# A change to a kernel

A Trainium2 kernel in Tile for eight cores. Each change is traced through the code before it is run; then its result is given, and at the end why.

## The reference

~~~python
import jax, jax.numpy as jnp
from jax import lax
import numpy as np
D_MODEL = 1024
BATCH = 1
SEQ = 1024
DEPTH = 1
CHUNK = 64
D_RNN = 1280
N_LRU_BLOCKS = 16
LRU_BLOCK = D_RNN // N_LRU_BLOCKS
CONV_WIDTH = 4
LRU_C = 8.0
N_HEADS = 16
N_KV_HEADS = 4
HEAD_DIM = 64
Q_GROUP = N_HEADS // N_KV_HEADS
WINDOW = 128
WINDOW_CHUNKS = WINDOW // CHUNK
D_ATTN = N_HEADS * HEAD_DIM
D_KV = N_KV_HEADS * HEAD_DIM
D_FF = ((-(-8 * D_MODEL // 3)) + 255) // 256 * 256
RMS_EPS = 1e-6
IN_SPLITS = [D_RNN, D_RNN, D_ATTN, D_KV, D_KV, D_MODEL, D_MODEL]
D_IN = sum(IN_SPLITS)
kernel_name = "hybrid_rglru_swa_sink_alibi_sandwich"
def rms_norm(x, g):
    xf = x.astype(jnp.float32)
    y = xf * lax.rsqrt(jnp.mean(xf * xf, axis=-1, keepdims=True) + RMS_EPS)
    return (y * g.astype(jnp.float32)).astype(x.dtype)
def _lru_combine(left, right):
    a_l, b_l = left
    a_r, b_r = right
    return a_l * a_r, a_r * b_l + b_r
def rg_lru_branch(u, conv_w, conv_b, w_rg, b_rg, w_ig, b_ig, lru_lambda):
    B, S, _ = u.shape
    u = lax.conv_general_dilated(
        u, conv_w[:, None, :].astype(u.dtype), window_strides=(1,),
        padding=[(CONV_WIDTH - 1, 0)], dimension_numbers=("NWC", "WIO", "NWC"),
        feature_group_count=D_RNN) + conv_b
    ub = u.reshape(B, S, N_LRU_BLOCKS, LRU_BLOCK)
    r = jax.nn.sigmoid(jnp.einsum("bsnc,ncd->bsnd", ub, w_rg).reshape(B, S, D_RNN) + b_rg)
    i = jax.nn.sigmoid(jnp.einsum("bsnc,ncd->bsnd", ub, w_ig).reshape(B, S, D_RNN) + b_ig)
    log_a = -LRU_C * r.astype(jnp.float32) * jax.nn.softplus(-lru_lambda.astype(jnp.float32))
    a = jnp.exp(log_a)
    b = jnp.sqrt(-jnp.expm1(2.0 * log_a)) * (i * u).astype(jnp.float32)
    _, h = lax.associative_scan(_lru_combine, (a, b), axis=1)
    return h.astype(u.dtype)
def _shift_chunks(t, s):
    if s == 0:
        return t
    pad = [(0, 0), (s, 0)] + [(0, 0)] * (t.ndim - 2)
    return jnp.pad(t, pad)[:, : t.shape[1]]
def sliding_window_sink_attention(q, k, v, attn_sinks):
    B, S, _ = q.shape
    NC = S // CHUNK
    KB = WINDOW_CHUNKS * CHUNK
    q = q.reshape(B, NC, CHUNK, N_KV_HEADS, Q_GROUP, HEAD_DIM)
    k = k.reshape(B, NC, CHUNK, N_KV_HEADS, HEAD_DIM)
    v = v.reshape(B, NC, CHUNK, N_KV_HEADS, HEAD_DIM)
    kb = jnp.concatenate([_shift_chunks(k, s) for s in reversed(range(WINDOW_CHUNKS))], axis=2)
    vb = jnp.concatenate([_shift_chunks(v, s) for s in reversed(range(WINDOW_CHUNKS))], axis=2)
    scale = HEAD_DIM ** -0.5
    scores = jnp.einsum("bcqkgd,bcskd->bckgqs", q, kb).astype(jnp.float32) * scale
    slopes = jnp.exp2(-8.0 * (jnp.arange(N_HEADS, dtype=jnp.float32) + 1.0) / N_HEADS)
    qi = jnp.arange(CHUNK)[:, None]
    kj = jnp.arange(KB)[None, :]
    dist = jnp.abs(qi + (WINDOW_CHUNKS - 1) * CHUNK - kj).astype(jnp.float32)
    alibi = (-slopes[:, None, None] * dist).reshape(N_KV_HEADS, Q_GROUP, CHUNK, KB)
    scores = scores + alibi
    src_chunk = jnp.arange(NC)[:, None] - (WINDOW_CHUNKS - 1) + kj // CHUNK
    valid = src_chunk >= 0
    scores = jnp.where(valid[None, :, None, None, None, :], scores, -jnp.inf)
    sink = jnp.broadcast_to(attn_sinks.astype(jnp.float32).reshape(1, 1, N_KV_HEADS, Q_GROUP, 1, 1),
                            scores.shape[:-1] + (1,))
    probs = jax.nn.softmax(jnp.concatenate([scores, sink], axis=-1), axis=-1)[..., :-1]
    out = jnp.einsum("bckgqs,bcskd->bcqkgd", probs.astype(v.dtype), vb)
    return out.reshape(B, S, D_ATTN)
def setup_float32(seed: int = 0) -> dict:
    key = jax.random.key(0)
    ks = jax.random.split(key, 24)
    f32 = jnp.float32
    L = DEPTH
    def nrm(k, shape, fan_in):
        return jax.random.normal(k, shape, f32) * (fan_in ** -0.5)
    def gain(k, shape):
        return 1.0 + 0.05 * jax.random.normal(k, shape, f32)
    u = jax.random.uniform(ks[9], (L, D_RNN), f32, 0.9, 0.999)
    a0 = u ** (1.0 / LRU_C)
    lru_lambda = jnp.log(a0) - jnp.log1p(-a0)
    return {
        "x": jax.random.normal(ks[0], (BATCH, SEQ, D_MODEL), f32),
        "norm_pre_mix": gain(ks[1], (L, D_MODEL)),
        "w_in": nrm(ks[2], (L, D_MODEL, D_IN), D_MODEL),
        "conv_w": nrm(ks[3], (L, CONV_WIDTH, D_RNN), CONV_WIDTH),
        "conv_b": 0.02 * jax.random.normal(ks[4], (L, D_RNN), f32),
        "w_rg": nrm(ks[5], (L, N_LRU_BLOCKS, LRU_BLOCK, LRU_BLOCK), LRU_BLOCK),
        "b_rg": 0.02 * jax.random.normal(ks[6], (L, D_RNN), f32),
        "w_ig": nrm(ks[7], (L, N_LRU_BLOCKS, LRU_BLOCK, LRU_BLOCK), LRU_BLOCK),
        "b_ig": 0.02 * jax.random.normal(ks[8], (L, D_RNN), f32),
        "lru_lambda": lru_lambda,
        "attn_sinks": 0.5 * jax.random.normal(ks[10], (L, N_HEADS), f32),
        "w_lru_br": nrm(ks[11], (L, D_RNN, D_MODEL), D_RNN),
        "w_attn_br": nrm(ks[12], (L, D_ATTN, D_MODEL), D_ATTN),
        "b_gate": 0.02 * jax.random.normal(ks[13], (L, 2 * D_MODEL), f32),
        "w_out": nrm(ks[14], (L, D_MODEL, D_MODEL), D_MODEL),
        "norm_post_mix": gain(ks[15], (L, D_MODEL)),
        "norm_pre_ffn": gain(ks[16], (L, D_MODEL)),
        "w_ffn_gate": nrm(ks[17], (L, D_MODEL, D_FF), D_MODEL),
        "w_ffn_up": nrm(ks[18], (L, D_MODEL, D_FF), D_MODEL),
        "w_ffn_down": nrm(ks[19], (L, D_FF, D_MODEL), D_FF),
        "norm_post_ffn": gain(ks[20], (L, D_MODEL)),
    }
def reference_float32(x, norm_pre_mix, w_in, conv_w, conv_b, w_rg, b_rg, w_ig, b_ig, lru_lambda,
              attn_sinks, w_lru_br, w_attn_br, b_gate, w_out, norm_post_mix,
              norm_pre_ffn, w_ffn_gate, w_ffn_up, w_ffn_down, norm_post_ffn):
    bounds = [0] + [int(c) for c in np.cumsum(IN_SPLITS)]
    for l in range(DEPTH):
        h = rms_norm(x, norm_pre_mix[l])
        proj = h @ w_in[l]
        lru_u, lru_y, q, k, v, g_lru_pre, g_attn_pre = [
            proj[..., bounds[j]:bounds[j + 1]] for j in range(len(IN_SPLITS))]
        g_lru = jax.nn.sigmoid(g_lru_pre + b_gate[l, :D_MODEL])
        g_attn = jax.nn.sigmoid(g_attn_pre + b_gate[l, D_MODEL:])
        lru_h = rg_lru_branch(lru_u, conv_w[l], conv_b[l], w_rg[l], b_rg[l],
                              w_ig[l], b_ig[l], lru_lambda[l])
        lru_out = lru_h * jax.nn.gelu(lru_y)
        attn_out = sliding_window_sink_attention(q, k, v, attn_sinks[l])
        merged = g_lru * (lru_out @ w_lru_br[l]) + g_attn * (attn_out @ w_attn_br[l])
        mix = merged @ w_out[l]
        x = x + rms_norm(mix, norm_post_mix[l])
        h = rms_norm(x, norm_pre_ffn[l])
        f = (jax.nn.silu(h @ w_ffn_gate[l]) * (h @ w_ffn_up[l])) @ w_ffn_down[l]
        x = x + rms_norm(f, norm_post_ffn[l])
    return x
_drawn_inputs = setup_float32
def setup_float32(seed=0):
    import zlib
    import numpy as np
    out = dict(_drawn_inputs(seed))
    spreads = {}
    factors = {'b_rg': 8.0, 'b_ig': 8.0, 'b_gate': 8.0}
    for name, (base, spread) in spreads.items():
        noise = np.random.default_rng([zlib.crc32(name.encode()), seed]).standard_normal(out[name].shape)
        drawn = base * np.exp(spread * noise) if base else spread * noise
        out[name] = __import__('jax').numpy.asarray(drawn.astype(out[name].dtype))
    for name, factor in factors.items():
        out[name] = (out[name] * factor).astype(out[name].dtype)
    return out
def setup_inputs():
    return {k: jnp.asarray(v).astype(jnp.bfloat16) for k, v in setup_float32(0).items()}
def reference(**inputs):
    out = reference_float32(**{k: v.astype(jnp.float32) for k, v in inputs.items()})
    return jax.tree.map(lambda v: v.astype(jnp.bfloat16), out)
~~~

## The kernel

This version passes the check below. Parts that the changes do not touch are left out, as marked.

~~~python
import numpy as np
import ml_dtypes
from concourse import mybir, bass
from concourse.libnrt import PhysicalAddress, logical_to_physical_core_id
from concourse.replica_groups import get_dma_mask_from_physical
F32 = mybir.dt.float32
BF = mybir.dt.bfloat16
ACT = mybir.ActivationFunctionType
ALU = mybir.AluOpType
AX = mybir.AxisListType
ALL = [list(range(8))]
CORES = ("core_a", "core_b", "hbm")
EPS = 1e-6
ENG = mybir.EngineType
def input_shard_spec():
    return {
        "x": (None, CORES, None),
        "conv_w": (None, None, CORES),
        "conv_b": (None, CORES),
        "b_rg": (None, CORES),
        "b_ig": (None, CORES),
        "lru_lambda": (None, CORES),
        "w_rg": (None, CORES, None, None),
        "w_ig": (None, CORES, None, None),
        "attn_sinks": (None, CORES),
    }
def kernel(tc, ins, outs):
    with tc.manual_schedule(engines={ENG.PE, ENG.Activation, ENG.DVE, ENG.SP, ENG.Pool}):
        body(tc, ins, outs)
def body(tc, ins, outs):
# ... lines 31 to 50 left out
    def sdma(dst, src, depth=4):
        i = nc.sync.dma_start(out=dst, in_=src)
        if len(stream) >= depth:
            tc.add_manual_dep(i.ins, stream[-depth].ins.name,
                              mybir.DependencyInfo(mybir.DependencyClass.Sync, mybir.DependencyReason.DATA), reason="pace")
        stream.append(i)
        return i
# ... lines 58 to 63 left out
    ):
        turn = {"big": 0, "sml": 0}
        def psbig(name):
            turn["big"] += 1
            return pp.tile([128, 1024], F32, name=name, offset=(turn["big"] - 1) % 3 * 4096)
        def psat(name, slot):
            return pp.tile([128, 1024], F32, name=name, offset=slot * 4096)
        def bank(name, b, shape=(128, 512), dt=F32):
            return pp.tile(list(shape), dt, name=name, offset=b * 2048)
        def psml(name, shape=(128, 512), dt=F32):
            turn["sml"] += 1
            return bank(name, 6 + turn["sml"] % 2, shape, dt)
        wph = tc.sbuf_pool(name="ph1", bufs=1)
        p1 = wph.__enter__()
        def t1_(name, shape, dt, **kw):
            return p1.tile(list(shape), dt, name=name, **kw)
        win = {}
        WN = {"u0": 128, "mix": 128, "q": 128, "y0": 128, "v": 64, "g0": 128, "g1": 128}
        for nm in ("u0", "mix", "q", "y0"):
            win[nm] = t1_("win_" + nm, (128, 8, WN[nm]), BF)
        hown = [t1_("hown%d" % a, (128, 2, 128), BF) for a in range(4)]
        acc0 = t1_("acc0", (128, 1024), F32, tag="acc", bufs=2)
        wgt = t1_("wgt", (128, 6, 128), BF)
        qT = t1_("qT", (64, 8, 2, 2, 64), BF)
        kT = t1_("kT", (64, 1024), BF)
        uc0, uc1 = t1_("uc0", (128, 1024), BF), t1_("uc1", (128, 1024), BF)
        tr0 = t1_("tr0", (128, 1024), F32)
        tri1 = t1_("tri1", (64, 1024), F32)
        gzt = t1_("gzt", (128, 2, 1024), BF, tag="sb", bufs=2)
        gz = [gzt[:, j, :] for j in range(2)]
        sb_0 = t1_("sb0", (128, 8, 128), F32, tag="sb", bufs=2)
        V1, V2 = t1_("V1", (128, 8, 64), BF), t1_("V2", (128, 9, 64), BF)
        ti0 = t1_("ti0", (128, 1024), BF)
        bb1 = t1_("bb1", (64, 1024), BF)
        a0 = t1_("a0", (128, 1024), F32)
        a1 = t1_("a1", (64, 1024), F32)
        y0, y1 = t1_("y0", (128, 1024), BF), t1_("y1", (64, 1024), BF)
        xo = cp.tile([128, 1024], BF, name="xo")
        nc.sync.dma_start(out=xo[:], in_=ins["x"][0, :, :])
        ident = cp.tile([128, 128], BF, name="ident")
        nc.scalar.dma_start(out=ident[:], in_=t_id[:, :])
        grow = cp.tile([8, 2, 128], BF, name="grow")
        nc.gpsimd.dma_start(out=grow[:, 0, :], in_=ins["norm_pre_mix"][0, :].rearrange("(k p) -> k p", p=128))
        nc.gpsimd.dma_start(out=grow[:, 1, :], in_=ins["norm_pre_ffn"][0, :].rearrange("(k p) -> k p", p=128))
        ones = cp.tile([128, 128], BF, name="ones")
        nc.gpsimd.memset(ones[:], 1.0)
        eps = cp.tile([128, 1], F32, name="eps")
        nc.vector.memset(eps[:], EPS)
        warm = cp.tile([128, 512], BF, name="warm")
        nc.vector.memset(warm[:], 0.0)
        for j in range(2):
            nc.vector.memset(gz[j], 0.0)
        nc.vector.memset(wgt[:], 0.0)
        nc.vector.memset(uc1[:], 0.0)
        dum = cp.tile([128, 1], F32, name="dum")
        def preload(func):
            nc.scalar.activation(dum[:], eps[:], func)
        preload(ACT.Sqrt)
        pid = nc.sync.partition_id()
        kvh = pid // 2
        for nm in ("v", "g0", "g1"):
            win[nm] = t1_("win_" + nm, (128, 8, WN[nm]), BF)
        def wld(nm, lo, n, start, eng=None):
            return (eng or nc.sync).dma_start(out=win[nm][:, :, lo:lo + n],
                                       in_=w_in[0, :, bass.ds(start, n)].rearrange("(k p) n -> p k n", p=128))
        wld("u0", 0, 128, pid * 160)
        wld("mix", 0, 32, pid * 160 + 1280 + 128)
        wld("mix", 32, 32, pid * 160 + 128)
        wld("mix", 64, 64, kvh * 64 + 3584)
        parf = cp.tile([128, 2, 8], F32, name="parf")
        nc.gpsimd.memset(parf[:], 0.0)
        prow = cp.tile([8, 160], BF, name="prow")
        nc.gpsimd.dma_start(out=prow[0:4, :], in_=ins["conv_w"][0, :, :])
        for j, nm in enumerate(["conv_b", "b_rg", "b_ig", "lru_lambda"]):
            nc.gpsimd.dma_start(out=prow[4 + j:5 + j, :], in_=ins[nm][0:1, :])
        sink = cp.tile([128, 1], BF, name="sink")
        def wgt_load(eng, g):
            w = ins[("w_rg", "w_ig")[g]]
            eng.dma_start(out=wgt[0:80, 2 * g, 0:80], in_=w[0, 0, :, :])
            eng.dma_start(out=wgt[80:128, 2 * g, 80:128], in_=w[0, 1, 0:48, 0:48])
            eng.dma_start(out=wgt[32:64, 2 * g + 1, 80:128], in_=w[0, 1, 48:80, 0:48])
            eng.dma_start(out=wgt[80:128, 4, 32 * g:32 * g + 32], in_=w[0, 1, 0:48, 48:80])
            eng.dma_start(out=wgt[32:64, 5, 32 * g:32 * g + 32], in_=w[0, 1, 48:80, 48:80])
        for j, nm in enumerate(("norm_post_mix", "norm_post_ffn")):
            nc.gpsimd.dma_start(out=gzt[0:1, j, :], in_=ins[nm][0:1, :])
        brow = cp.tile([2, 128], BF, name="brow")
        for j in range(2):
            nc.sync.dma_start(out=brow[j:j + 1, :], in_=ins["b_gate"][0:1, bass.ds(pid * 128 + j * 1024, 128)])
        nslope = cp.tile([128, 1], F32, name="nslope")
        nc.sync.dma_start(out=nslope[:], in_=t_slope[bass.ds(pid, 1), :].rearrange("a p -> p a"))
        erep = cp.tile([128, 128], BF, name="erep")
        nc.sync.dma_start(out=erep[:], in_=t_rep[bass.ds(pid, 1), :, :].rearrange("a p c -> (a p) c"))
        for h in range(2):
            nc.sync.dma_start(out=sink[h * 64:(h + 1) * 64, :], in_=ins["attn_sinks"][0:1, h:h + 1].broadcast_to([64, 1]))
        dst = cp.tile([128, 2, 128], F32, name="dst")
        def rstd_of(ssq, name, bias=None, pool=cp):
            sd = pool.tile([128, 1], F32, name=name + "_sd")
            nc.scalar.activation(sd[:], ssq, ACT.Sqrt, scale=1.0 / 1024.0, bias=(bias if bias is not None else eps[:, 0:1]))
            r = pool.tile([128, 1], F32, name=name + "_r")
            nc.vector.reciprocal(r[:], sd[:])
            return r
        junk = cp.tile([128, 1024], BF, name="junk")
        ssq = cp.tile([128, 2], F32, name="ssq")
        bsq = cp.tile([128, 1], F32, name="bsq")
        nc.vector.scalar_tensor_tensor(junk[:, 512:], xo[:, 512:], 1.0, xo[:, 512:], ALU.mult, ALU.mult, accum_out=ssq[:, 0:1])
        nc.scalar.activation(junk[:, 0:512], xo[:, 0:512], ACT.Square, accum_out=ssq[:, 1:2])
        nc.vector.tensor_scalar(bsq[:], ssq[:, 0:1], 1.0 / 1024.0, EPS, ALU.mult, ALU.add)
        rs = rstd_of(ssq[:, 1:2], "n1", bias=bsq[:, 0:1])
        nc.scalar.dma_start(out=dst[:], in_=t_dist[:, :, :])
# ... lines 173 to 179 left out
        gcol = cp.tile([128, 2, 8], BF, name="gcol")
        nc.vector.tensor_copy(gcol[:], gps[:])
        gmix, gpre = gcol[:, 0, :], gcol[:, 1, :]
        gcf = cp.tile([128, 8], F32, name="gcf")
        nc.gpsimd.tensor_copy(gcf[:], gpre)
        NQ = 4
        KQ = 8 // NQ
# ... lines 187 to 192 left out
        for a in range(NQ):
# ... lines 194 to 196 left out
            if a in (1, 3):
                nc.tensor.matmul(wup[:], lhsT=warm[:, 0:128], rhs=warm[:], start=True, stop=True)
            hlast = nc.vector.tensor_tensor(hown[a][:], pt[:], gmix[:, a * KQ:(a + 1) * KQ].unsqueeze(2).broadcast_to([128, KQ, 128]), ALU.mult)
            hT.append(p1.tile([128, 8, KQ, 128], BF, name="hT%d" % a))
        with tc.collective(replica_groups=ALL, shared_outs=[h[:] for h in hT], sems=NQ) as cc:
# ... lines 202 to 204 left out
            for a in range(NQ):
                cc.wait_inc(s[a], n[a], acquire=[hT[a][:]])
        prp = psml("prp", (128, 2, 8), BF)
        nc.tensor.transpose(prp[:, 0, :], prow[:, 0:128], ident[0:8, 0:8])
        nc.tensor.transpose(prp[0:64, 1, :], prow[:, 96:160], ident[0:8, 0:8])
        nc.vector.tensor_copy(parf[:, 0, :], prp[:, 0, :])
        nc.vector.tensor_copy(parf[32:64, 1, :], prp[32:64, 1, :])
        bgp = psml("bgp", (128, 2), BF)
        nc.tensor.transpose(bgp[:], brow[:], ident[0:2, 0:2])
        bgf = cp.tile([128, 2], F32, name="bgf")
        nc.vector.tensor_copy(bgf[:], bgp[:])
        sc = cp.tile([128, 2, 8], F32, name="sc")
        c2 = cp.tile([128, 2, 4], F32, name="c2")
        lo = cp.tile([64, 4], F32, name="lo")
        lam = parf[:, :, 7]
        nc.vector.tensor_scalar(sc[:, :, 0], lam, -1.0, None, ALU.mult)
        nc.vector.tensor_tensor(sc[:, :, 1], sc[:, :, 0], lam, ALU.max)
        nc.scalar.activation(sc[:, :, 2], sc[:, :, 1], ACT.Exp, scale=-1.0)
        nc.scalar.activation(sc[:, :, 3], sc[:, :, 2], ACT.Ln, bias=1.0)
        nc.vector.tensor_scalar(sc[:, :, 4], sc[:, :, 0], 0.0, None, ALU.max)
        nc.vector.tensor_tensor(sc[:, :, 5], sc[:, :, 4], sc[:, :, 3], ALU.add)
        nc.vector.tensor_scalar(c2[:, :, 0], sc[:, :, 5], 2.0, None, ALU.mult)
        nc.vector.tensor_scalar(c2[:, :, 1], sc[:, :, 5], -4.0, None, ALU.mult)
        nc.vector.tensor_scalar(c2[:, :, 2:4], parf[:, :, 5:7], 0.5, None, ALU.mult)
        nc.vector.tensor_copy(lo[0:32, 0:3], c2[32:64, 1, 0:3])
        nc.vector.tensor_copy(lo[32:64, 2:3], c2[32:64, 1, 3:4])
        sinkf = cp.tile([128, 1], F32, name="sinkf")
        nc.gpsimd.tensor_copy(sinkf[:], sink[:])
        bias = cp.tile([128, 2, 128], F32, name="bias")
        bias0 = cp.tile([128, 2, 128], F32, name="bias0")
        for b in (bias, bias0):
            nc.gpsimd.tensor_scalar(b[:], dst[:], nslope[:, 0:1], 1.0, ALU.mult, ALU.mult)
        nc.gpsimd.memset(bias0[:, 0, 64:128], -1e30)
        ls1 = p1.tile([128, 1024], BF, name="ls1")
        nc.gpsimd.memset(ls1[:], 0.0)
        nc.gpsimd.memset(V2[:, 0:1, :], 0.0)
        nc.gpsimd.memset(V2[:, 8:9, :], 0.0)
        qd = wld("q", 0, 128, pid * 128 + 2560)
        tc.add_manual_dep(qd.ins, hlast.ins.name, mybir.DependencyInfo(mybir.DependencyClass.Sync, mybir.DependencyReason.DATA), reason="behind the gather")
        wld("v", 0, 64, kvh * 64 + 3840)
        wld("y0", 0, 128, pid * 160 + 1280)
        wld("g0", 0, 128, pid * 128 + 4096)
        wld("g1", 0, 128, pid * 128 + 5120)
        wgt_load(nc.sync, 0)
        watt = wpd.tile([128, 8, 1024], BF, name="watt", offset=0)
        wl0 = wpd.tile([128, 8, 1024], BF, name="wl0", offset=16384)
        wl1 = wpd.tile([128, 2, 1024], BF, name="wl1", offset=32768)
        wout = wpo.tile([128, 8, 1024], BF, name="wout", offset=0)
# ... lines 253 to 262 left out
        NPRE = 6
        def gu_load(j, pool):
            i, which = j // 2, j % 2
            t = pool.tile([128, 8, 256], BF, name="gu%d" % j)
            src = ins[("w_ffn_gate", "w_ffn_up")[which]][0, :, i * 256:(i + 1) * 256].rearrange("(k p) n -> p k n", p=128)
            for h in range(2):
                sdma(t[:, 4 * h:4 * h + 4, :], src[:, 4 * h:4 * h + 4, :])
            gu[j] = t
        for j in range(NPRE):
            gu_load(j, wpf)
        def hrhs(k, lo_, hi_):
            return hT[k // KQ][:, lo_:hi_, k % KQ, :]
        def proj_q(ps, nm, a):
            for hf in range(2):
                for k in range(a * KQ, (a + 1) * KQ):
                    nc.tensor.matmul(ps[:, hf * 512:(hf + 1) * 512], lhsT=win[nm][:, k, :],
                                     rhs=hrhs(k, hf * 4, (hf + 1) * 4), start=(k == 0), stop=(k == 7))
        def proj(name, nm):
            ps = psbig(name)
            for hf in range(2):
                for k in range(8):
                    nc.tensor.matmul(ps[:, hf * 512:(hf + 1) * 512], lhsT=win[nm][:, k, :],
                                     rhs=hrhs(k, hf * 4, (hf + 1) * 4), start=(k == 0), stop=(k == 7))
            return ps
        psu, psm, psq = psbig("psu"), psbig("psm"), psbig("psq")
        gposts = []
        for j in range(2):
            gp = pp.tile([128, 1024], F32, name="gp%d" % j, offset=(8192, 12288)[j])
            for hf in range(2):
                nc.tensor.matmul(gp[:, hf * 512:(hf + 1) * 512], lhsT=ones[:], rhs=gz[j][:, hf * 512:(hf + 1) * 512], start=True, stop=True)
            g = cp.tile([128, 1024], BF, name="gpost%d" % j)
# ... lines 294 to 299 left out
        for a in range(NQ):
            proj_q(psq, "q", a)
        preload(ACT.Gelu_apprx_tanh)
        def conv_act(ps, r, t, acc):
            nc.scalar.activation(acc[r, :], ps[r, :], ACT.Identity, scale=parf[r, t, 3:4], bias=parf[r, t, 4:5])
        def conv_dve(ps, r, t, u, acc):
            cw = lambda k: parf[r, t, k:k + 1]
            for s in (1, 2):
                nc.vector.scalar_tensor_tensor(acc[r, s:], ps[r, 0:1024 - s], cw(3 - s), acc[r, s:], ALU.mult, ALU.add)
            nc.vector.scalar_tensor_tensor(u[r, 3:], ps[r, 0:1021], cw(0), acc[r, 3:], ALU.mult, ALU.add)
            nc.vector.tensor_copy(u[r, 0:3], acc[r, 0:3])
        R0, R1, L = slice(0, 128), slice(32, 64), slice(0, 32)
        acc1 = p1.tile([128, 1024], F32, name="acc1", tag="acc", bufs=2)
        conv_act(psu, R0, 0, acc0)
        nc.scalar.activation(kT[:], psm[64:128, :], ACT.Copy)
        nc.scalar.activation(y1[32:64, :], psm[0:32, :], ACT.Gelu_apprx_tanh)
        conv_act(psm, R1, 1, acc1)
        conv_dve(psu, R0, 0, uc0, acc0)
        conv_dve(psm, R1, 1, uc1, acc1)
        for h in range(2):
            nc.scalar.activation(qT[:, :, :, h, :], psq[h * 64:(h + 1) * 64, :].rearrange("p (j c q) -> p j c q", j=8, c=2), ACT.Copy, scale=0.125)
        preload(ACT.Exp)
        psv = psml("psv")
        for t in range(8):
            for k in range(8):
                nc.tensor.matmul(psv[:, t * 64:(t + 1) * 64], lhsT=hT[k // KQ][:, t, k % KQ, :], rhs=win["v"][:, k, :], start=(k == 0), stop=(k == 7))
        nc.scalar.activation(V1[:], psv[:].rearrange("p (t d) -> p t d", t=8), ACT.Copy)
        nc.gpsimd.tensor_copy(V2[0:64, 0:8, :], V1[0:64])
        nc.gpsimd.tensor_copy(V2[64:128, 1:9, :], V1[64:128])
        def proj_hf(ps, nm, hf, ks=range(8)):
            for k in ks:
                nc.tensor.matmul(ps[:, hf * 512:(hf + 1) * 512], lhsT=win[nm][:, k, :],
                                 rhs=hrhs(k, hf * 4, (hf + 1) * 4), start=(k == 0), stop=(k == 7))
        asend = p1.tile([128, 8, 128], BF, name="asend")
        gsend = p1.tile([128, 2, 8, 128], BF, name="gsend")
        sbs, nms = [], []
        def scores(bt):
            pss = psbig("pss%d" % bt)
            for ci in range(8):
                c = bt * 8 + ci
                lq = qT[:, c // 2, c % 2, :, :]
                if c % 2:
                    nc.tensor.matmul(pss[:, ci * 128:(ci + 1) * 128], lhsT=lq, rhs=kT[:, (c - 1) * 64:(c + 1) * 64], start=True, stop=True)
                else:
                    pc = max(c - 1, 0)
                    nc.tensor.matmul(pss[:, ci * 128:ci * 128 + 64], lhsT=lq, rhs=kT[:, c * 64:(c + 1) * 64], start=True, stop=True)
                    nc.tensor.matmul(pss[:, ci * 128 + 64:(ci + 1) * 128], lhsT=lq, rhs=kT[:, pc * 64:(pc + 1) * 64], start=True, stop=True)
            sb = sb_0 if bt == 0 else t1_("sb1", (128, 8, 128), F32, tag="sb", bufs=2)
            p4 = pss[:].rearrange("p (j c k) -> p j c k", j=4, c=2)
            s4 = sb[:].rearrange("p (j c) k -> p j c k", c=2)
            lo_ = 0
            if bt == 0:
                nc.vector.tensor_tensor(s4[:, 0, :, :], p4[:, 0, :, :], bias0[:], ALU.add)
                lo_ = 1
            nc.vector.tensor_tensor(s4[:, lo_:, :, :], p4[:, lo_:, :, :], bias[:].unsqueeze(1).broadcast_to([128, 4 - lo_, 2, 128]), ALU.add)
            mx = p1.tile([128, 8], F32, name="mx%d" % bt)
            nc.vector.tensor_reduce(mx[:], sb[:], axis=AX.X, op=ALU.max)
            nm = p1.tile([128, 8], F32, name="nm%d" % bt)
            nc.vector.tensor_scalar(nm[:], mx[:], sinkf[:, 0:1], -1.0, ALU.max, ALU.mult)
            nc.gpsimd.tensor_tensor(sb[:], sb[:], nm[:].unsqueeze(2).broadcast_to([128, 8, 128]), ALU.add)
            sbs.append(sb)
            nms.append(nm)
        psy = psat("psy", 2)
        scores(0)
        proj_hf(psy, "y0", 0, range(0, 4))
        scores(1)
        def gate_mm(name, ps, w0, w1):
            for hf in range(2):
                cs = slice(hf * 512, (hf + 1) * 512)
                nc.tensor.matmul(ps[:, cs], lhsT=wgt[:, w0, :], rhs=uc0[:, cs], start=True, stop=False)
                nc.tensor.matmul(ps[:, cs], lhsT=wgt[:, w1, :], rhs=uc1[:, cs], start=False, stop=True)
        th1 = p1.tile([128, 1024], F32, name="th1", tag="sb", bufs=2)
        pgr, pgi, pg1 = psat("pgr", 3), psat("pgi", 0), psat("pg1", 1)
        gate_mm("r", pgr, 0, 1)
        gate_mm("i", pgi, 2, 3)
        proj_hf(psy, "y0", 0, range(4, 8))
        gate_mm("1", pg1, 4, 5)
        proj_hf(psy, "y0", 1)
        pbs, dens = [], []
        def exps(bt):
            pb = p1.tile([128, 8, 128], BF, name="pb%d" % bt, tag="pb", bufs=2)
            den = p1.tile([128, 8], F32, name="den%d" % bt)
            es = p1.tile([128, 8], F32, name="es%d" % bt)
            nc.scalar.activation(pb[:], sbs[bt][:], ACT.Exp)
            nc.scalar.activation(es[:], nms[bt][:], ACT.Exp, bias=sinkf[:, 0:1])
            pbs.append(pb)
            dens.append((den, es))
        def pden(bt):
            den, es = dens[bt]
            nc.vector.tensor_reduce(den[:], pbs[bt][:], axis=AX.X, op=ALU.add)
        def pmul(bt):
            den, es = dens[bt]
            nc.vector.tensor_tensor(den[:], den[:], es[:], ALU.add)
            nc.vector.reciprocal(es[:], den[:])
            nc.vector.tensor_tensor(pbs[bt][:], pbs[bt][:], es[:].unsqueeze(2).broadcast_to([128, 8, 128]), ALU.mult)
        def ptrans(bt):
            ptp = psml("ptp%d" % bt, (128, 8, 128), BF)
            for ci in range(8):
                nc.tensor.transpose(ptp[:, ci, :], pbs[bt][:, ci, :], ident[:])
            pT = p1.tile([128, 8, 128], BF, name="pT%d" % bt, tag="pT", bufs=2)
            nc.vector.tensor_copy(pT[:], ptp[:])
            return pT
        def pv(bt, pT, part):
            pso = psml("pso%d%d" % (bt, part))
            for ci in range(4):
                c = bt * 8 + part * 4 + ci
                vt = V1[:, c // 2, :] if c % 2 else V2[:, c // 2, :]
                nc.tensor.matmul(pso[0:64, ci * 128:(ci + 1) * 128], lhsT=vt, rhs=pT[:, part * 4 + ci, :], start=True, stop=True)
            for h in range(2):
                o = asend[h * 64:(h + 1) * 64, 4 * bt + 2 * part:4 * bt + 2 * part + 2, :].rearrange("p s (c q) -> p (s c) q", c=2)
                i = pso[0:64, :].rearrange("p (c x) -> p c x", c=4)[:, :, h * 64:(h + 1) * 64]
                nc.scalar.activation(o, i, ACT.Copy)
        asq0 = p1.tile([128, 1024], F32, name="asq0", tag="acc", bufs=2)
        asq1 = p1.tile([64, 1024], F32, name="asq1", tag="acc", bufs=2)
        s0 = p1.tile([128, 1024], BF, name="s0", tag="s", bufs=2)
        s1 = p1.tile([64, 1024], BF, name="s1", tag="s", bufs=2)
        ls0 = p1.tile([128, 1024], BF, name="ls0")
        nc.scalar.activation(tr0[:], pgr[:], ACT.Tanh, scale=0.5, bias=c2[:, 0, 2:3])
        nc.scalar.activation(ti0[:], pgi[:], ACT.Tanh, scale=0.5, bias=c2[:, 0, 3:4])
        exps(0)
        nc.scalar.activation(tri1[:], pg1[0:64, :], ACT.Tanh, scale=0.5, bias=lo[:, 2:3])
        nc.scalar.activation(a0[:], tr0[:], ACT.Exp, scale=c2[:, 0, 1:2], bias=c2[:, 0, 1:2])
        exps(1)
        nc.scalar.activation(tr0[:], tr0[:], ACT.Tanh, scale=c2[:, 0, 0:1], bias=c2[:, 0, 0:1])
        nc.scalar.activation(a1[R1, :], tri1[L, :], ACT.Exp, scale=lo[L, 1:2], bias=lo[L, 1:2])
        nc.vector.scalar_tensor_tensor(ti0[:], ti0[:], 1.0, uc0[:], ALU.add, ALU.mult)
        nc.gpsimd.tensor_tensor(asq0[:], a0[:], ti0[:], ALU.mult)
        nc.gpsimd.tensor_tensor(ti0[:], asq0[:], ti0[:], ALU.add)
        psg0, psg1 = psat("psg0", 0), psat("psg1", 1)
        proj_hf(psg0, "g0", 0)
        pden(0)
        pmul(0)
        pden(1)
        pT0 = ptrans(0)
        proj_hf(psg0, "g0", 1, range(0, 6))
        pv(0, pT0, 0)
        pv(0, pT0, 1)
        nc.scalar.activation(th1[R1, :], tri1[L, :], ACT.Tanh, scale=lo[L, 0:1], bias=lo[L, 0:1])
        preload(ACT.Sqrt)
        nc.scalar.activation(s0[:], tr0[:], ACT.Sqrt)
        pmul(1)
        nc.vector.scalar_tensor_tensor(bb1[R1, :], tri1[R1, :], 1.0, uc1[R1, :], ALU.add, ALU.mult)
        nc.gpsimd.tensor_tensor(asq1[R1, :], a1[R1, :], bb1[R1, :], ALU.mult)
        nc.gpsimd.tensor_tensor(bb1[R1, :], asq1[R1, :], bb1[R1, :], ALU.add)
        proj_hf(psg0, "g0", 1, range(6, 8))
        proj_hf(psg1, "g1", 0, range(0, 1))
        pT1 = ptrans(1)
        proj_hf(psg1, "g1", 0, range(1, 6))
        pv(1, pT1, 0)
        pv(1, pT1, 1)
        nc.scalar.activation(s1[R1, :], th1[R1, :], ACT.Sqrt)
        nc.vector.tensor_tensor(ti0[:], ti0[:], s0[:], ALU.mult)
        nc.vector.tensor_tensor_scan(ls0[:], a0[:], ti0[:], 0.0, ALU.mult, ALU.add)
        preload(ACT.Gelu_apprx_tanh)
        nc.scalar.activation(y0[:], psy[:], ACT.Gelu_apprx_tanh)
        preload(ACT.Sigmoid)
        proj_hf(psg1, "g1", 0, range(6, 8))
        proj_hf(psg1, "g1", 1)
        nc.vector.tensor_tensor(bb1[R1, :], bb1[R1, :], s1[R1, :], ALU.mult)
        nc.vector.tensor_tensor_scan(ls1[R1, :], a1[R1, :], bb1[R1, :], 0.0, ALU.mult, ALU.add)
        nc.vector.tensor_tensor(ls1[R1, :], ls1[R1, :], y1[R1, :], ALU.mult)
        nc.vector.tensor_tensor(ls0[:], ls0[:], y0[:], ALU.mult)
        for j, pg in enumerate((psg0, psg1)):
            nc.scalar.activation(gsend[:, j, :, :], pg[:].rearrange("p (s t) -> p s t", s=8), ACT.Sigmoid, bias=bgf[:, j:j + 1])
        recA = cp.tile([128, 8, 128], BF, name="recA")
        recL0 = cp.tile([128, 8, 128], BF, name="recL0")
        recL1 = cp.tile([128, 8, 128], BF, name="recL1")
        recG = [cp.tile([128, 8, 128], BF, name="recG%d" % j) for j in range(2)]
        with tc.collective(replica_groups=ALL, shared_outs=[recA[:], recL0[:], recL1[:], recG[0][:], recG[1][:]], sems=5) as cc:
# ... lines 469 to 478 left out
            def psa_mm(ms):
                for m in ms:
                    for k in range(8):
                        nc.tensor.matmul(psA[m // 4][:, (m % 4) * 128:(m % 4 + 1) * 128], lhsT=watt[:, k, m * 128:(m + 1) * 128],
                                         rhs=recA[:, k, :], start=(k == 0), stop=(k == 7))
# ... lines 484 to 487 left out
            ls1r = p1.tile([128, 8, 128], BF, name="ls1r", tag="pb", bufs=2)
# ... lines 489 to 496 left out
        with tc.sbuf_pool(name="ph2", bufs=1, reuse_waits="tile") as p2:
# ... lines 498 to 500 left out
            rl1 = p2.tile([128, 2, 128], BF, name="rl1")
            rl1b = p2.tile([128, 2, 128], BF, name="rl1b")
# ... lines 503 to 507 left out
            for hf in range(2):
                sl = slice(hf * 4, hf * 4 + 4)
                t = p2.tile([128, 512], F32, name="t1_%d" % hf, tag="f", bufs=4)[:].rearrange("p (m t) -> p m t", m=4)
# ... lines 511 to 514 left out
            def psl_mm(ms, ks):
                for m in ms:
                    cs = slice(m * 128, (m + 1) * 128)
                    for k in ks:
                        nc.tensor.matmul(psL[m // 4][:, (m % 4) * 128:(m % 4 + 1) * 128], lhsT=(wl0[:, k, cs] if k < 8 else wl1[:, k - 8, cs]),
                                         rhs=(recL0[:, k, :] if k < 8 else rl1[:, k - 8, :]), start=False, stop=(k == 9 and m % 4 == 3))
# ... lines 521 to 523 left out
            for hf in range(2):
                sl = slice(hf * 4, hf * 4 + 4)
                t2 = p2.tile([128, 512], F32, name="t2_%d" % hf, tag="f", bufs=4)[:].rearrange("p (m t) -> p m t", m=4)
                g = p2.tile([128, 4, 128], BF, name="mg%d" % hf)
# ... lines 528 to 530 left out
            PARTS = ((0, 256), (256, 512), (512, 768), (768, 1024))
            PARTF = ((0, 512), (512, 768), (768, 1024))
# ... lines 533 to 538 left out
            wdA = wpd.tile([128, 22, 512], BF, name="wdA", offset=0)
            wdB = wpd.tile([128, 22, 256], BF, name="wdB", offset=22 * 1024)
            wdC = p2.tile([128, 22, 256], BF, name="wdC")
# ... lines 542 to 546 left out
            H = [slice(0, 512), slice(512, 1024)]
            def part_norm(ps, gain, name, parts):
                last = len(parts) - 1
                ss = p2.tile([128, 4], F32, name=name + "_ss")
                bs = p2.tile([128, 4], F32, name=name + "_bs")
                A = p2.tile([128, 1024], F32, name=name + "_A", tag="A", bufs=1)
# ... lines 553 to 561 left out
            xb = [p2.tile([128, 256], BF, name="xb%d" % a) for a in range(4)]
            ss2 = p2.tile([128, 4], F32, name="ss2")
            bs2 = p2.tile([128, 1], F32, name="bs2")
# ... lines 565 to 570 left out
            for a in range(4):
# ... lines 572 to 574 left out
                h = p2.tile([128, 2, 128], BF, name="h2%d" % a)
# ... lines 576 to 585 left out
            dhi = p2.tile([128, 128], BF, name="dhi")
            dlo = p2.tile([128, 128], BF, name="dlo")
            nc.vector.tensor_scalar(dhi[:], ident[:], r2[:, 0:1], None, ALU.mult)
            nc.vector.scalar_tensor_tensor(dlo[:], ident[:], r2[:, 0:1], dhi[:], ALU.mult, ALU.subtract)
            r2b = p2.tile([128, 128], F32, name="r2b")
            def spread_r2():
                psR = bank("psR", 4, (128, 128))
                nc.tensor.matmul(psR[:], lhsT=ones[:], rhs=dhi[:], start=True, stop=False)
                nc.tensor.matmul(psR[:], lhsT=ones[:], rhs=dlo[:], start=False, stop=True)
                nc.vector.tensor_copy(r2b[:], psR[:])
            preload(ACT.Silu)
            x2 = p2.tile([128, 1024], F32, name="x2")
            oall = [wpo.tile([128, 8, 512], BF, name="oall%d" % a, offset=a * 8192) for a in range(2)]
# ... lines 599 to 601 left out
            for gi, g0 in enumerate(range(0, 22, 4)):
# ... lines 603 to 616 left out
                sg = p2.tile([128, 512], F32, name="sg", tag="f", bufs=4)
                uu = p2.tile([128, 512], F32, name="uu", tag="f", bufs=4)
# ... lines 619 to 621 left out
                aT = p2.tile([128, nm_, 128], BF, name="aT%d" % gi)
# ... lines 623 to 633 left out
            ob = [p2.tile([128, 512], BF, name="ob%d" % a) for a in range(2)]
# ... lines 635 to 658 left out
~~~

## The check

Each version is built for the chip and then run in the instruction-level simulator with its race detector on. The run must end, and the outputs must be finite and agree with the reference within bounds. A version can fail by a data race, a semaphore race, a deadlock, NaN or inf, wrong values, a read of memory that it has not written, or a refusal by the build. The simulator fills memory that was never written with NaN and refuses most reads of bytes that still belong to an earlier tile. Tile gives a tile its slot at its first write; tiles of one tag take their slots in the order in which the code first writes them, while other ready work may be reordered; a deadlock over slots is found when the kernel is built.

## Change 1, to the kernel above

~~~diff
--- before.py
+++ after.py
@@ -82,13 +82,18 @@
         for nm in ("u0", "mix", "q", "y0"):
             win[nm] = t1_("win_" + nm, (128, 8, WN[nm]), BF)
         hown = [t1_("hown%d" % a, (128, 2, 128), BF) for a in range(4)]
-        acc0 = t1_("acc0", (128, 1024), F32, tag="acc", bufs=2)
-        wgt = t1_("wgt", (128, 6, 128), BF)
+        acc0 = t1_("acc0", (128, 1024), F32, tag="acc", bufs=1)
+        wst = t1_("wst", (128, 2, 160), BF)
+        wrp = t1_("wrp", (128, 2, 80), BF)
+        wC = t1_("wC", (128, 2, 4, 128), BF)
+        wB = t1_("wB", (128, 2, 640), BF)
+        wD = t1_("wD", (128, 2, 128), BF)
         qT = t1_("qT", (64, 8, 2, 2, 64), BF)
         kT = t1_("kT", (64, 1024), BF)
-        uc0, uc1 = t1_("uc0", (128, 1024), BF), t1_("uc1", (128, 1024), BF)
+        uc0, ucP = t1_("uc0", (128, 1024), BF), t1_("ucP", (128, 256), BF)
+        up, accP = t1_("up", (128, 260), F32), t1_("accP", (128, 256), F32)
         tr0 = t1_("tr0", (128, 1024), F32)
-        tri1 = t1_("tri1", (64, 1024), F32)
+        triP = t1_("triP", (128, 512), F32)
         gzt = t1_("gzt", (128, 2, 1024), BF, tag="sb", bufs=2)
         gz = [gzt[:, j, :] for j in range(2)]
         sb_0 = t1_("sb0", (128, 8, 128), F32, tag="sb", bufs=2)
@@ -96,7 +101,6 @@
         ti0 = t1_("ti0", (128, 1024), BF)
         bb1 = t1_("bb1", (64, 1024), BF)
         a0 = t1_("a0", (128, 1024), F32)
-        a1 = t1_("a1", (64, 1024), F32)
         y0, y1 = t1_("y0", (128, 1024), BF), t1_("y1", (64, 1024), BF)
         xo = cp.tile([128, 1024], BF, name="xo")
         nc.sync.dma_start(out=xo[:], in_=ins["x"][0, :, :])
@@ -113,8 +117,8 @@
         nc.vector.memset(warm[:], 0.0)
         for j in range(2):
             nc.vector.memset(gz[j], 0.0)
-        nc.vector.memset(wgt[:], 0.0)
-        nc.vector.memset(uc1[:], 0.0)
+        nc.vector.memset(wst[:], 0.0)
+        nc.vector.memset(up[0:32, 0:3], 0.0)
         dum = cp.tile([128, 1], F32, name="dum")
         def preload(func):
             nc.scalar.activation(dum[:], eps[:], func)
@@ -131,19 +135,18 @@
         wld("mix", 32, 32, pid * 160 + 128)
         wld("mix", 64, 64, kvh * 64 + 3584)
         parf = cp.tile([128, 2, 8], F32, name="parf")
-        nc.gpsimd.memset(parf[:], 0.0)
         prow = cp.tile([8, 160], BF, name="prow")
+        prow4 = cp.tile([8, 4, 32], BF, name="prow4")
         nc.gpsimd.dma_start(out=prow[0:4, :], in_=ins["conv_w"][0, :, :])
         for j, nm in enumerate(["conv_b", "b_rg", "b_ig", "lru_lambda"]):
             nc.gpsimd.dma_start(out=prow[4 + j:5 + j, :], in_=ins[nm][0:1, :])
         sink = cp.tile([128, 1], BF, name="sink")
         def wgt_load(eng, g):
             w = ins[("w_rg", "w_ig")[g]]
-            eng.dma_start(out=wgt[0:80, 2 * g, 0:80], in_=w[0, 0, :, :])
-            eng.dma_start(out=wgt[80:128, 2 * g, 80:128], in_=w[0, 1, 0:48, 0:48])
-            eng.dma_start(out=wgt[32:64, 2 * g + 1, 80:128], in_=w[0, 1, 48:80, 0:48])
-            eng.dma_start(out=wgt[80:128, 4, 32 * g:32 * g + 32], in_=w[0, 1, 0:48, 48:80])
-            eng.dma_start(out=wgt[32:64, 5, 32 * g:32 * g + 32], in_=w[0, 1, 48:80, 48:80])
+            eng.dma_start(out=wst[0:80, g, 0:80], in_=w[0, 0, :, :])
+            eng.dma_start(out=wst[80:128, g, 80:160], in_=w[0, 1, 0:48, :])
+            for j in range(4):
+                eng.dma_start(out=wrp[32 * j:32 * j + 32, g, :], in_=w[0, 1, 48:80, :])
         for j, nm in enumerate(("norm_post_mix", "norm_post_ffn")):
             nc.gpsimd.dma_start(out=gzt[0:1, j, :], in_=ins[nm][0:1, :])
         brow = cp.tile([2, 128], BF, name="brow")
@@ -155,6 +158,7 @@
         nc.sync.dma_start(out=erep[:], in_=t_rep[bass.ds(pid, 1), :, :].rearrange("a p c -> (a p) c"))
         for h in range(2):
             nc.sync.dma_start(out=sink[h * 64:(h + 1) * 64, :], in_=ins["attn_sinks"][0:1, h:h + 1].broadcast_to([64, 1]))
+        wgt_load(nc.sync, 0)
         dst = cp.tile([128, 2, 128], F32, name="dst")
         def rstd_of(ssq, name, bias=None, pool=cp):
             sd = pool.tile([128, 1], F32, name=name + "_sd")
@@ -206,16 +210,15 @@
                 cc.wait_inc(s[a], n[a], acquire=[hT[a][:]])
         prp = psml("prp", (128, 2, 8), BF)
         nc.tensor.transpose(prp[:, 0, :], prow[:, 0:128], ident[0:8, 0:8])
-        nc.tensor.transpose(prp[0:64, 1, :], prow[:, 96:160], ident[0:8, 0:8])
-        nc.vector.tensor_copy(parf[:, 0, :], prp[:, 0, :])
-        nc.vector.tensor_copy(parf[32:64, 1, :], prp[32:64, 1, :])
+        nc.vector.tensor_copy(prow4[:], prow[:, 128:160].unsqueeze(1).broadcast_to([8, 4, 32]))
+        nc.tensor.transpose(prp[:, 1, :], prow4[:].rearrange("p j c -> p (j c)"), ident[0:8, 0:8])
+        nc.vector.tensor_copy(parf[:], prp[:])
         bgp = psml("bgp", (128, 2), BF)
         nc.tensor.transpose(bgp[:], brow[:], ident[0:2, 0:2])
         bgf = cp.tile([128, 2], F32, name="bgf")
         nc.vector.tensor_copy(bgf[:], bgp[:])
         sc = cp.tile([128, 2, 8], F32, name="sc")
         c2 = cp.tile([128, 2, 4], F32, name="c2")
-        lo = cp.tile([64, 4], F32, name="lo")
         lam = parf[:, :, 7]
         nc.vector.tensor_scalar(sc[:, :, 0], lam, -1.0, None, ALU.mult)
         nc.vector.tensor_tensor(sc[:, :, 1], sc[:, :, 0], lam, ALU.max)
@@ -226,12 +229,12 @@
         nc.vector.tensor_scalar(c2[:, :, 0], sc[:, :, 5], 2.0, None, ALU.mult)
         nc.vector.tensor_scalar(c2[:, :, 1], sc[:, :, 5], -4.0, None, ALU.mult)
         nc.vector.tensor_scalar(c2[:, :, 2:4], parf[:, :, 5:7], 0.5, None, ALU.mult)
-        nc.vector.tensor_copy(lo[0:32, 0:3], c2[32:64, 1, 0:3])
-        nc.vector.tensor_copy(lo[32:64, 2:3], c2[32:64, 1, 3:4])
         sinkf = cp.tile([128, 1], F32, name="sinkf")
         nc.gpsimd.tensor_copy(sinkf[:], sink[:])
         bias = cp.tile([128, 2, 128], F32, name="bias")
         bias0 = cp.tile([128, 2, 128], F32, name="bias0")
+        for w in (wC, wB, wD):
+            nc.gpsimd.memset(w[:], 0.0)
         for b in (bias, bias0):
             nc.gpsimd.tensor_scalar(b[:], dst[:], nslope[:, 0:1], 1.0, ALU.mult, ALU.mult)
         nc.gpsimd.memset(bias0[:, 0, 64:128], -1e30)
@@ -239,13 +242,17 @@
         nc.gpsimd.memset(ls1[:], 0.0)
         nc.gpsimd.memset(V2[:, 0:1, :], 0.0)
         nc.gpsimd.memset(V2[:, 8:9, :], 0.0)
+        nc.vector.tensor_copy(wB[:].rearrange("p g (j x) -> p g j x", j=4)[:, :, :, 0:32], wst[:, :, 128:160].unsqueeze(2).broadcast_to([128, 2, 4, 32]))
+        for j in range(4):
+            r = slice(32 * j, 32 * j + 32)
+            nc.gpsimd.tensor_copy(wC[r, :, j, 80:128], wrp[r, :, 0:48])
+            nc.gpsimd.tensor_copy(wD[r, :, r], wrp[r, :, 48:80])
         qd = wld("q", 0, 128, pid * 128 + 2560)
         tc.add_manual_dep(qd.ins, hlast.ins.name, mybir.DependencyInfo(mybir.DependencyClass.Sync, mybir.DependencyReason.DATA), reason="behind the gather")
         wld("v", 0, 64, kvh * 64 + 3840)
         wld("y0", 0, 128, pid * 160 + 1280)
         wld("g0", 0, 128, pid * 128 + 4096)
         wld("g1", 0, 128, pid * 128 + 5120)
-        wgt_load(nc.sync, 0)
         watt = wpd.tile([128, 8, 1024], BF, name="watt", offset=0)
         wl0 = wpd.tile([128, 8, 1024], BF, name="wl0", offset=16384)
         wl1 = wpd.tile([128, 2, 1024], BF, name="wl1", offset=32768)
@@ -309,21 +316,24 @@
             nc.vector.scalar_tensor_tensor(u[r, 3:], ps[r, 0:1021], cw(0), acc[r, 3:], ALU.mult, ALU.add)
             nc.vector.tensor_copy(u[r, 0:3], acc[r, 0:3])
         R0, R1, L = slice(0, 128), slice(32, 64), slice(0, 32)
-        acc1 = p1.tile([128, 1024], F32, name="acc1", tag="acc", bufs=2)
         conv_act(psu, R0, 0, acc0)
+        nc.scalar.activation(up[0:32, 3:259], psm[32:64, 0:256], ACT.Copy)
+        for j in range(1, 4):
+            nc.scalar.activation(up[32 * j:32 * j + 32, 0:259], psm[32:64, 256 * j - 3:256 * j + 256], ACT.Copy)
         nc.scalar.activation(kT[:], psm[64:128, :], ACT.Copy)
         nc.scalar.activation(y1[32:64, :], psm[0:32, :], ACT.Gelu_apprx_tanh)
-        conv_act(psm, R1, 1, acc1)
         conv_dve(psu, R0, 0, uc0, acc0)
-        conv_dve(psm, R1, 1, uc1, acc1)
+        nc.vector.tensor_scalar(accP[:], up[:, 3:259], parf[:, 1, 3:4], parf[:, 1, 4:5], ALU.mult, ALU.add)
+        for k in (2, 1, 0):
+            nc.vector.scalar_tensor_tensor(accP[:] if k else ucP[:], up[:, k:k + 256], parf[:, 1, k:k + 1], accP[:], ALU.mult, ALU.add)
         for h in range(2):
             nc.scalar.activation(qT[:, :, :, h, :], psq[h * 64:(h + 1) * 64, :].rearrange("p (j c q) -> p j c q", j=8, c=2), ACT.Copy, scale=0.125)
-        preload(ACT.Exp)
         psv = psml("psv")
         for t in range(8):
             for k in range(8):
                 nc.tensor.matmul(psv[:, t * 64:(t + 1) * 64], lhsT=hT[k // KQ][:, t, k % KQ, :], rhs=win["v"][:, k, :], start=(k == 0), stop=(k == 7))
         nc.scalar.activation(V1[:], psv[:].rearrange("p (t d) -> p t d", t=8), ACT.Copy)
+        preload(ACT.Exp)
         nc.gpsimd.tensor_copy(V2[0:64, 0:8, :], V1[0:64])
         nc.gpsimd.tensor_copy(V2[64:128, 1:9, :], V1[64:128])
         def proj_hf(ps, nm, hf, ks=range(8)):
@@ -361,19 +371,23 @@
             nms.append(nm)
         psy = psat("psy", 2)
         scores(0)
+        scores(1)
+        def gate_mm(ps, g):
+            for hf in range(2):
+                cs = slice(hf * 512, (hf + 1) * 512)
+                nc.tensor.matmul(ps[:, cs], lhsT=wst[:, g, 0:128], rhs=uc0[:, cs], start=True, stop=False)
+                for j in (2 * hf, 2 * hf + 1):
+                    nc.tensor.matmul(ps[:, 256 * j:256 * j + 256], lhsT=wC[:, g, j, :], rhs=ucP[:], start=False, stop=(j % 2 == 1))
+        pgr, pgi, pg1 = psat("pgr", 3), psat("pgi", 0), psat("pg1", 1)
+        gate_mm(pgr, 0)
+        gate_mm(pgi, 1)
         proj_hf(psy, "y0", 0, range(0, 4))
-        scores(1)
-        def gate_mm(name, ps, w0, w1):
-            for hf in range(2):
-                cs = slice(hf * 512, (hf + 1) * 512)
-                nc.tensor.matmul(ps[:, cs], lhsT=wgt[:, w0, :], rhs=uc0[:, cs], start=True, stop=False)
-                nc.tensor.matmul(ps[:, cs], lhsT=wgt[:, w1, :], rhs=uc1[:, cs], start=False, stop=True)
-        th1 = p1.tile([128, 1024], F32, name="th1", tag="sb", bufs=2)
-        pgr, pgi, pg1 = psat("pgr", 3), psat("pgi", 0), psat("pg1", 1)
-        gate_mm("r", pgr, 0, 1)
-        gate_mm("i", pgi, 2, 3)
+        for g in range(2):
+            o = pg1[:, 256 * g:256 * g + 256]
+            for j in range(4):
+                nc.tensor.matmul(o, lhsT=wB[:, g, 128 * j:128 * j + 128], rhs=uc0[:, 256 * j:256 * j + 256], start=(j == 0), stop=False)
+            nc.tensor.matmul(o, lhsT=wD[:, g, :], rhs=ucP[:], start=False, stop=True)
         proj_hf(psy, "y0", 0, range(4, 8))
-        gate_mm("1", pg1, 4, 5)
         proj_hf(psy, "y0", 1)
         pbs, dens = [], []
         def exps(bt):
@@ -409,19 +423,25 @@
                 o = asend[h * 64:(h + 1) * 64, 4 * bt + 2 * part:4 * bt + 2 * part + 2, :].rearrange("p s (c q) -> p (s c) q", c=2)
                 i = pso[0:64, :].rearrange("p (c x) -> p c x", c=4)[:, :, h * 64:(h + 1) * 64]
                 nc.scalar.activation(o, i, ACT.Copy)
-        asq0 = p1.tile([128, 1024], F32, name="asq0", tag="acc", bufs=2)
-        asq1 = p1.tile([64, 1024], F32, name="asq1", tag="acc", bufs=2)
-        s0 = p1.tile([128, 1024], BF, name="s0", tag="s", bufs=2)
-        s1 = p1.tile([64, 1024], BF, name="s1", tag="s", bufs=2)
+        asq0 = p1.tile([128, 1024], F32, name="asq0", tag="acc", bufs=1)
+        a1 = p1.tile([128, 1024], F32, name="a1", tag="sb", bufs=2)
+        a1P, th1, asq1 = (p1.tile([128, 256], F32, name=n) for n in ("a1P", "th1", "asq1"))
+        bbP, s1 = (p1.tile([128, 256], BF, name=n) for n in ("bbP", "s1"))
+        s0 = p1.tile([128, 1024], BF, name="s0", tag="s", bufs=1)
         ls0 = p1.tile([128, 1024], BF, name="ls0")
         nc.scalar.activation(tr0[:], pgr[:], ACT.Tanh, scale=0.5, bias=c2[:, 0, 2:3])
         nc.scalar.activation(ti0[:], pgi[:], ACT.Tanh, scale=0.5, bias=c2[:, 0, 3:4])
         exps(0)
-        nc.scalar.activation(tri1[:], pg1[0:64, :], ACT.Tanh, scale=0.5, bias=lo[:, 2:3])
+        for g in range(2):
+            nc.scalar.activation(triP[:, 256 * g:256 * g + 256], pg1[:, 256 * g:256 * g + 256], ACT.Tanh, scale=0.5, bias=c2[:, 1, 2 + g:3 + g])
         nc.scalar.activation(a0[:], tr0[:], ACT.Exp, scale=c2[:, 0, 1:2], bias=c2[:, 0, 1:2])
         exps(1)
         nc.scalar.activation(tr0[:], tr0[:], ACT.Tanh, scale=c2[:, 0, 0:1], bias=c2[:, 0, 0:1])
-        nc.scalar.activation(a1[R1, :], tri1[L, :], ACT.Exp, scale=lo[L, 1:2], bias=lo[L, 1:2])
+        nc.scalar.activation(a1P[:], triP[:, 0:256], ACT.Exp, scale=c2[:, 1, 1:2], bias=c2[:, 1, 1:2])
+        nc.scalar.activation(th1[:], triP[:, 0:256], ACT.Tanh, scale=c2[:, 1, 0:1], bias=c2[:, 1, 0:1])
+        preload(ACT.Sqrt)
+        nc.scalar.activation(s0[:], tr0[:], ACT.Sqrt)
+        nc.scalar.activation(s1[:], th1[:], ACT.Sqrt)
         nc.vector.scalar_tensor_tensor(ti0[:], ti0[:], 1.0, uc0[:], ALU.add, ALU.mult)
         nc.gpsimd.tensor_tensor(asq0[:], a0[:], ti0[:], ALU.mult)
         nc.gpsimd.tensor_tensor(ti0[:], asq0[:], ti0[:], ALU.add)
@@ -434,20 +454,18 @@
         proj_hf(psg0, "g0", 1, range(0, 6))
         pv(0, pT0, 0)
         pv(0, pT0, 1)
-        nc.scalar.activation(th1[R1, :], tri1[L, :], ACT.Tanh, scale=lo[L, 0:1], bias=lo[L, 0:1])
-        preload(ACT.Sqrt)
-        nc.scalar.activation(s0[:], tr0[:], ACT.Sqrt)
         pmul(1)
-        nc.vector.scalar_tensor_tensor(bb1[R1, :], tri1[R1, :], 1.0, uc1[R1, :], ALU.add, ALU.mult)
-        nc.gpsimd.tensor_tensor(asq1[R1, :], a1[R1, :], bb1[R1, :], ALU.mult)
-        nc.gpsimd.tensor_tensor(bb1[R1, :], asq1[R1, :], bb1[R1, :], ALU.add)
+        nc.vector.scalar_tensor_tensor(bbP[:], triP[:, 256:512], 1.0, ucP[:], ALU.add, ALU.mult)
+        nc.gpsimd.tensor_tensor(asq1[:], a1P[:], bbP[:], ALU.mult)
+        nc.gpsimd.tensor_tensor(bbP[:], asq1[:], bbP[:], ALU.add)
+        for j in range(4):
+            nc.gpsimd.tensor_copy(a1[R1, 256 * j:256 * j + 256], a1P[32 * j:32 * j + 32, :])
         proj_hf(psg0, "g0", 1, range(6, 8))
         proj_hf(psg1, "g1", 0, range(0, 1))
         pT1 = ptrans(1)
         proj_hf(psg1, "g1", 0, range(1, 6))
         pv(1, pT1, 0)
         pv(1, pT1, 1)
-        nc.scalar.activation(s1[R1, :], th1[R1, :], ACT.Sqrt)
         nc.vector.tensor_tensor(ti0[:], ti0[:], s0[:], ALU.mult)
         nc.vector.tensor_tensor_scan(ls0[:], a0[:], ti0[:], 0.0, ALU.mult, ALU.add)
         preload(ACT.Gelu_apprx_tanh)
@@ -455,7 +473,8 @@
         preload(ACT.Sigmoid)
         proj_hf(psg1, "g1", 0, range(6, 8))
         proj_hf(psg1, "g1", 1)
-        nc.vector.tensor_tensor(bb1[R1, :], bb1[R1, :], s1[R1, :], ALU.mult)
+        for j in range(4):
+            nc.vector.tensor_tensor(bb1[R1, 256 * j:256 * j + 256], bbP[32 * j:32 * j + 32, :], s1[32 * j:32 * j + 32, :], ALU.mult)
         nc.vector.tensor_tensor_scan(ls1[R1, :], a1[R1, :], bb1[R1, :], 0.0, ALU.mult, ALU.add)
         nc.vector.tensor_tensor(ls1[R1, :], ls1[R1, :], y1[R1, :], ALU.mult)
         nc.vector.tensor_tensor(ls0[:], ls0[:], y0[:], ALU.mult)
~~~

### Trace

1. Hunks in order.
- Allocation: tag "acc" goes from bufs 2 to 1. `wgt`, `uc1`, `tri1` and the own slot of `a1` go. `wst`, `wrp`, `wC`, `wB`, `wD`, `ucP`, `up`, `accP`, `triP` come.
- Memsets: `wgt` and `uc1` become `wst` and `up[0:32, 0:3]`.
- Parameters: the `parf` memset goes, `prow4` comes. `wgt_load` fills `wst` and `wrp`, and its g=0 call moves up.
- `prp`: the second transpose reads `prow4`, one copy fills `parf`, and `lo` goes.
- Pool memsets of `wC`, `wB`, `wD`, then copies into them (DVE for `wB`, Pool for the others).
- Convolution: ACT copies `psm[32:64]` into `up`, then DVE runs four full-width operations. `preload(ACT.Exp)` moves.
- Gates: new `gate_mm`, `pg1` split into two column groups, PE order changed.
- Scan operands: `a1` takes tag "sb"; packed `a1P`, `th1`, `asq1`, `bbP`, `s1`. Both square roots move up.
- Unpacking: Pool copies into `a1[R1]`, DVE products into `bb1[R1]`.

2. Layout. Row 32j+c of a packed tile holds channel 128+c at times 256j to 256j+255. `prow4` repeats `prow[:, 128:160]` four times, so its flattened (8, 128) form transposes to rows 32j+c carrying channel 128+c. Both transposes fill 128 rows of `prp`, at columns 0:8 and 8:16. The copy `parf[:], prp[:]` writes all of `parf`, so the lost memset leaves no hole. `c2[:, 1, :]` is then valid on every row, which replaces `lo`.

3. Does `up` have unwritten bytes under its readers? j=0 writes columns 3:259, and the memset gives 0:3. j=1 reads `psm` columns 253:512, j=2 509:768, j=3 765:1024, each 259 wide into 0:259. Readers span k:k+256 with k at most 3, so the last column read is 258. Column 259 is neither written nor read. Tap k multiplies u[t-3+k], held at t+k: the causal convolution. k=2 and k=1 write `accP` in place, k=0 writes all 256 columns of `ucP`. The ACT copies start at partitions 0, 32, 64 and 96. Closed.

4. Main gate weights. `wst[0:80, g, 0:80]` is block 0, and `wst[80:128, g, 80:160]` is block 1 rows 0:48. The other corners keep the DVE memset. Columns 0:128 are the first-128-output weights; columns 128:160 lead to the last 32 outputs. `wrp` rows 32j to 32j+31 hold block 1 rows 48:80. `wC[r, :, j, 80:128]` takes its columns 0:48, so with rhs `ucP` only time block j contributes, into outputs 80 to 127, at `ps[:, 256 * j:256 * j + 256]`. That is the right time range.

5. Is the `wB` window right, with stride 160 on the write and 128 on the read? The view gives x = 640/4 = 160, so data sit at 0, 160, 320 and 480, each 32 wide. Windows start at 0, 128, 256 and 384, so the nonzero columns inside are 0:32, 32:64, 64:96 and 96:128. No window catches a neighbour's data. Matmul j therefore puts time block j on rows 32j to 32j+31 and zeros elsewhere, and the sum over j packs the result. `wD[r, :, r]` is block diagonal and adds the last channels. Correct.

6. Who fills `wrp` and `wst` for g=1 before the copies? `wgt_load(nc.sync, 0)` now precedes them. The call with g=1 is in left-out lines, so its place relative to the new copies cannot be read. Had it stood after them, `wrp[:, 1, :]` would be read unwritten. The printed lines neither show nor exclude this, and the verdict cannot rest on it. For g=0 the DMAs precede the copies in the text, so Tile orders them. `wC`, `wB` and `wD` are memset before the copies.

7. PSUM bits in `gate_mm`: the first matmul has start=True over a full 512-column bank. The two 256-column matmuls with start=False find their bits set and add. The stop flag falls only on odd j; the Trainium skill's PSUM page says last_mm has no observable effect.

8. `pg1`: both groups lie in bank 2 of slot 1. g=0 finishes all five matmuls before g=1's start clears the bank's bits. Only bits are cleared, not data, as that PSUM page states, and g=0 receives no further add. Can ACT read columns 0:256 while PE writes 256:512? The reads come later in the text than all ten matmuls, and Tile serializes two engines in one bank of a tensor, so ACT waits. Closed.

9. Bank reuse with the new PE order. pgr takes banks 6 and 7 after `psv` is read into `V1`. pgi takes 0 and 1 after `pss0`, pg1 takes 2 and 3 after `pss1`, and psy takes 4 and 5 after `psq`. DVE reads `pss0` and `pss1` after the convolutions, which need only `psu` and `up`; ACT fills `up` before `qT` and `V1`. No step waits on a later PE instruction. The psml count is unchanged, so bank parity holds.

10. Tag slots. "sb" with two slots: `gzt` slot 0, `sb0` slot 1, `sb1` slot 0 after the gp matmuls, `a1` slot 1 after `sb0`. `sb0`'s last read is the Exp in `exps(0)`. `a1` is first written by Pool after `asq1` and `bbP`, whose inputs come from ACT operations after that Exp. No cycle. "acc" with one slot: `acc0`'s last read is the `conv_dve` copy, and `asq0` is written later by Pool, needing `a0`. No cycle. "s" holds only `s0`.

11. Space per partition: removed 4096+1536+2048+4096+4096+2048 = 17920. Added in p1: 640+320+2048+2560+512+512+1040+1024+2048+3072+1024 = 14800. `cp` grows by about 240. The total shrinks.

12. Arithmetic of the packed chain: `triP` has r in 0:256 and i in 256:512, with biases `c2[:, 1, 2]` and `c2[:, 1, 3]`. `a1P` uses c2 index 1 and `th1` index 0, as `a0` and `tr0` do. `bbP` becomes (1+a)(1+t)u, later times `s1`: the same form as `ti0`. `s0` reads `tr0` after its in-place Tanh, and `s1` reads `th1` after its write. Copy in `pv` runs under the Sqrt table; the Trainium skill's ScalarE page says copy is in every set.

13. Unpacking: `bb1[R1, 256j:...]` has both inputs starting at partition 32j, the same quadrant, with output at 32. The scan reads `a1`, `bb1` on 32:64, all 1024 columns written by four copies each. Is the Pool copy from `a1P[32 * j:...]` to partitions 32:64 legal? Starts are multiples of 32, and all operands are in SBUF. The Trainium skill gives the cores 16 native partitions each but does not say that a copy with different starts is refused. This stays a residual doubt.

14. Removed names: `lo`, `tri1`, `uc1`, `wgt` and `acc1` have no printed reader left. No cross-engine wait is lost with them beyond what their replacements carry.

15. Weighing. No certain fault appears. The riskiest accesses are the shifted Pool copies of `a1P`, and the read of `wrp` for g=1, whose loader is unseen. The narrowest index, the 160/128 stride of `wB`, closes in step 5, and the `up` edges close in step 3. A pass is forecast.

Verdict before the run: it passes the check (chance of passing: 77 in 100).

### Result

The version passed the check.

## Why change 1 passed

A near version gave wrong values:

~~~text
AssertionError: relative error 8.907497e-02 > 2e-2
assert 0.08907497161386344 < 0.02
~~~

From that version to this one:

~~~diff
--- before.py
+++ after.py
@@ -230,5 +230,4 @@
         nc.vector.tensor_scalar(c2[:, :, 1], sc[:, :, 5], -4.0, None, ALU.mult)
         nc.vector.tensor_scalar(c2[:, :, 2:4], parf[:, :, 5:7], 0.5, None, ALU.mult)
-        nc.vector.tensor_copy(wB[:].rearrange("p g (j x) -> p g j x", j=4)[:, :, :, 0:32], wst[:, :, 128:160].unsqueeze(2).broadcast_to([128, 2, 4, 32]))
         sinkf = cp.tile([128, 1], F32, name="sinkf")
         nc.gpsimd.tensor_copy(sinkf[:], sink[:])
@@ -244,4 +243,5 @@
         nc.gpsimd.memset(V2[:, 0:1, :], 0.0)
         nc.gpsimd.memset(V2[:, 8:9, :], 0.0)
+        nc.vector.tensor_copy(wB[:].rearrange("p g (j x) -> p g j x", j=4)[:, :, :, 0:32], wst[:, :, 128:160].unsqueeze(2).broadcast_to([128, 2, 4, 32]))
         for j in range(4):
             r = slice(32 * j, 32 * j + 32)
~~~

The change could most easily have broken at `wB`, where two engines write the same bytes. `for w in (wC, wB, wD): nc.gpsimd.memset(w[:], 0.0)` clears the whole tile, and the DVE `tensor_copy` then puts `wst[:, :, 128:160]` into it. In the passing version the copy stands after the memset in the text. Tile tracks write-after-write by the order in which the code writes, so the memset runs first and the four 32-wide pieces of each gate survive.

The near version had the copy before `sinkf`, ahead of that memset. The memset then came last and left `wB` all zero for both gates. Each gate's four matmuls with `lhsT=wB[:, g, 128 * j:128 * j + 128]` added nothing to `pg1`. Only the `wD` matmul remained, so the gates of the last 32 channels lost 48 of their 80 inputs. Everything stays finite, no access is unordered, and no byte is unwritten. That fits the message, a relative error of 0.089 against 0.02. The message names no buffer; the two versions differ only in the place of this one line.

The deciding rule comes from the code order and Tile's dependency tracking: the last writer in the text wins.

The trace in hindsight. Step 6 decided it: "`wC`, `wB` and `wD` are memset before the copies". Step 5 supplies the 160/128 stride.

Step 9 is false in "which need only `psu` and `up`": the convolutions also read `parf`, `acc0` and `accP`. Step 13 is false in "four copies each": `bb1` is filled by four `nc.vector.tensor_tensor` products; only `a1` gets four copies. Step 10 is false in "whose inputs come from ACT operations after that Exp": that holds for `a1P` and `triP`, but `bbP` also reads `ucP`, which DVE writes in the convolution; no cycle follows from it.

Step 6 left the g=1 load open on left-out lines; the pass settles that it precedes its readers in the run. Step 13's doubt about shifted Pool copies is settled for build and simulator. The trace did not examine the Pool memset of `wC` and `wD` followed by Pool copies at starts 32, 64 and 96, where different cores serve the same partitions.

To carry over. When a change zero-fills a tile and then places blocks in it, check for each such tile that the memset stands before every partial write in the text, especially when different engines write. A memset placed later erases the blocks without any race or NaN.
